# A change to a kernel

A Trainium2 kernel in Tile. Each change is traced through the code before it is run; then its result is given, and at the end why.

## The inputs

From the reference program:

~~~python
D_MODEL = 1024
BATCH = 1
SEQ = 512
DEPTH = 1
DA_HEADS = 8
DA_DK = 64
DA_DV = 2 * DA_DK
Q_BLOCK = 128
ML_HEADS = 4
ML_DK = 128
ML_DV = 256
ML_CHUNK = 128
CONV_K = 4
PEER_HEADS = 8
PEER_TOPK = 16
N_KEYS = 128
N_EXPERTS = N_KEYS * N_KEYS
PEER_DKEY = 128
PEER_CHUNK = 128
DA_QK_W = DA_HEADS * 2 * DA_DK
DA_V_W = DA_HEADS * DA_DV
ML_QK_W = ML_HEADS * ML_DK
ML_V_W = ML_HEADS * ML_DV
IN_SIZES = (DA_QK_W, DA_QK_W, DA_V_W, ML_QK_W, ML_QK_W, ML_V_W, ML_V_W,
            ML_HEADS, ML_HEADS, D_MODEL, D_MODEL)
IN_W = sum(IN_SIZES)
ALPHA = (2 * DEPTH) ** 0.25
BETA = (8 * DEPTH) ** -0.25
LN_EPS = 1e-5
kernel_name = "hybrid_diffattn_mlstm_peer_deepnorm_adaln"
_drawn_inputs = setup_inputs
def setup_inputs(seed: int = 0) -> dict:
    key = jax.random.key(seed)
    ks = jax.random.split(key, 26)
    f32 = jnp.float32
    nrm = lambda k, shape, s: jax.random.normal(k, shape, f32) * s
    gain = lambda k, shape: 1.0 + 0.02 * jax.random.normal(k, shape, f32)
    b_if = jnp.stack([0.1 * jax.random.normal(ks[4], (DEPTH, ML_HEADS), f32),
                      jnp.linspace(3.0, 6.0, ML_HEADS, dtype=f32)[None, :]
                      + 0.1 * jax.random.normal(ks[5], (DEPTH, ML_HEADS), f32)], axis=1)
    return {
        "x": nrm(ks[0], (BATCH, SEQ, D_MODEL), 1.0),
        "c": nrm(ks[1], (BATCH, D_MODEL), 1.0),
        "w_ada": nrm(ks[2], (DEPTH, D_MODEL, 6 * D_MODEL), 0.5 * D_MODEL ** -0.5),
        "b_ada": nrm(ks[3], (DEPTH, 6 * D_MODEL), 0.02),
        "w_in": nrm(ks[6], (DEPTH, D_MODEL, IN_W), D_MODEL ** -0.5),
        "b_if": b_if,
        "conv_w": nrm(ks[7], (DEPTH, CONV_K, 2 * ML_QK_W), CONV_K ** -0.5),
        "conv_b": nrm(ks[8], (DEPTH, 2 * ML_QK_W), 0.02),
        "da_lambda": nrm(ks[9], (DEPTH, 4, DA_DK), 0.1),
        "da_subln_g": gain(ks[10], (DEPTH, DA_DV)),
        "ml_norm_g": gain(ks[11], (DEPTH, ML_V_W)),
        "w_br_attn": nrm(ks[12], (DEPTH, DA_V_W, D_MODEL), BETA * DA_V_W ** -0.5),
        "w_br_mlstm": nrm(ks[13], (DEPTH, ML_V_W, D_MODEL), BETA * ML_V_W ** -0.5),
        "w_out": nrm(ks[14], (DEPTH, D_MODEL, D_MODEL), BETA * D_MODEL ** -0.5),
        "ln1_g": gain(ks[15], (DEPTH, D_MODEL)),
        "ln1_b": nrm(ks[16], (DEPTH, D_MODEL), 0.02),
        "peer_wq": nrm(ks[17], (DEPTH, D_MODEL, PEER_HEADS * PEER_DKEY), D_MODEL ** -0.5),
        "peer_keys": nrm(ks[18], (DEPTH, 2, N_KEYS, PEER_DKEY // 2), (PEER_DKEY // 2) ** -0.5),
        "peer_u": nrm(ks[19], (DEPTH, N_EXPERTS, D_MODEL), D_MODEL ** -0.5),
        "peer_v": nrm(ks[20], (DEPTH, N_EXPERTS, D_MODEL), BETA * PEER_HEADS ** -0.5),
        "ln2_g": gain(ks[21], (DEPTH, D_MODEL)),
        "ln2_b": nrm(ks[22], (DEPTH, D_MODEL), 0.02),
    }
def setup_inputs(seed=0):
    import zlib
    import numpy as np
    out = dict(_drawn_inputs(seed))
    spreads = {}
    factors = {'b_ada': 8.0,
     'b_if': 3.12,
     'conv_w': 5.294,
     'conv_b': 64.0,
     'da_lambda': 8.0,
     'da_subln_g': 61.728,
     'ml_norm_g': 64.0,
     'ln1_g': 7.963,
     'ln1_b': 7.982,
     'ln2_g': 7.468,
     'ln2_b': 7.748,
     'peer_wq': 4.786,
     'peer_keys': 4.757,
     'peer_u': 5.278,
     'peer_v': 4.678}
    for name, (base, spread) in spreads.items():
        noise = np.random.default_rng([zlib.crc32(name.encode()), seed]).standard_normal(out[name].shape)
        drawn = base * np.exp(spread * noise) if base else spread * noise
        out[name] = __import__('jax').numpy.asarray(drawn.astype(out[name].dtype))
    for name, factor in factors.items():
        out[name] = (out[name] * factor).astype(out[name].dtype)
    return out
~~~

## The kernel

This version passes the check below. Parts that the changes do not touch are left out, as marked.

~~~python
import numpy as np
import concourse.bacc as _bacc
import concourse.bass as bass
import concourse.tile as _tile
from concourse import mybir
from concourse.bass_utils import run_bass_kernel_spmd as _run
F32 = mybir.dt.float32
F16 = mybir.dt.float16
BF16 = mybir.dt.bfloat16
U32 = mybir.dt.uint32
AF = mybir.ActivationFunctionType
ALU = mybir.AluOpType
AX = mybir.AxisListType
PSUM = bass.MemoryType.PSUM
DRAM = bass.MemoryType.DRAM
D = 1024
T = 512
NT = 4
NJ = 8
HA = 8
HM = 4
ALPHA = 2.0 ** 0.25
EPS = 1e-5
NEG = -1.0e30
S_ACT = 16.0
S_W = 256.0
S_U = 64.0
S_V = 16.0
S_G = 4096.0
S_AT = 32768.0
S_Y = 4.0
S_WT = 4.0
Z = 1.0 / (S_ACT * S_W)
N1 = 72
OGN = [3, 3, 7, 7]
FILL_A = 2000
FILL_B = 2560
FILL_E = 6000
FILL_M = 1280
FILL_G = 640
FILL_S = 4700
FILL_R = 1600
FILL_H = 7000
DBG = {}
class Ordered:
    def __init__(self, tc):
        self.tc, self.prev = tc, None
    def _link(self, r):
        i = r.ins
        if self.prev is not None:
            self.tc.add_manual_dep(
                i, self.prev.name,
                mybir.DependencyInfo(mybir.DependencyClass.NoSync, mybir.DependencyReason.DATA),
                reason="order")
        self.prev = i
    def matmul(self, *a, **k):
        self._link(self.tc.nc.tensor.matmul(*a, **k))
    def transpose(self, *a, **k):
        self._link(self.tc.nc.tensor.transpose(*a, **k))
def body(tc, x, c, w_ada, b_ada, wz, wif, b_if, conv_w, conv_b, lam, subg, mlg,
         wba, wbm, wout, ln1g, ln1b, wq, keys, u, v, ln2g, ln2b, out):
    nc = tc.nc
    V, A, G = nc.vector, nc.scalar, nc.gpsimd
    pool = tc.tile_pool
    P = Ordered(tc)
    def dump(name, ap):
        if name in DBG:
            nc.sync.dma_start(DBG[name], ap)
    with pool(name="cst", bufs=1) as cst, pool(name="wts", bufs=1) as wts, \
            pool(name="keep", bufs=1) as keep, pool(name="bg", bufs=1) as bg, \
            pool(name="wk", bufs=1) as wk, pool(name="dr", bufs=1, space=DRAM) as dr, \
            pool(name="ps", bufs=1, space=PSUM) as psp:
        def big(shape, dt, name):
            return bg.tile(shape, dt, name=name, tag="big", bufs=4)
        def t4(name, shape=(128, 1024), dt=F32):
            return wk.tile(list(shape), dt, name=name, tag="t4", bufs=4)
        def t2(name, shape=(128, T), dt=F32):
            return wk.tile(list(shape), dt, name=name, tag="t2", bufs=6)
        def small(name, n, bufs=4, dt=F32):
            return wk.tile([128, n], dt, name=name, tag=name, bufs=bufs)
        def ps_mm():
            return psp.tile([128, 512], F32, name="mm", tag="mm", bufs=2)
        def ps_s():
            return psp.tile([128, 512], F32, name="s", tag="s", bufs=3)
        def ps_tr():
            return psp.tile([128, 4, 128], F32, name="tr", tag="tr", bufs=2)
        def ps_o():
            return psp.tile([128, 512], F32, name="o", tag="o", bufs=1)
        jp = cst.tile([128, 128], F32, name="jp")
        G.iota(jp, pattern=[[1, 128]], base=0, channel_multiplier=-1,
               allow_small_or_imprecise_dtypes=True)
        ident = cst.tile([128, 128], F32, name="ident")
        V.tensor_scalar(ident, jp, 0.0, None, op0=ALU.is_equal)
        identb = cst.tile([128, 128], BF16, name="identb")
        V.tensor_scalar(identb, jp, 0.0, None, op0=ALU.is_equal)
        tri = cst.tile([128, 128], F32, name="tri")
        V.tensor_scalar(tri, jp, 0.0, None, op0=ALU.is_ge)
        negT = cst.tile([128, 128], F32, name="negT")
        V.tensor_scalar(negT, jp, 0.0, NEG, op0=ALU.is_lt, op1=ALU.mult)
        negm = cst.tile([128, 128], BF16, name="negm")
        V.tensor_scalar(negm, jp, 0.0, NEG, op0=ALU.is_gt, op1=ALU.mult)
        ones = cst.tile([128, 128], F32, name="ones")
        V.memset(ones, 1.0)
        mhalf = cst.tile([128, 16], F32, name="mhalf")
        V.memset(mhalf, -0.5)
        def rsqrt(o, i):
            G.tensor_tensor(o, i, mhalf[:, :i.shape[1]], op=ALU.pow)
        def split(hi, lo, src, scale):
            A.activation(hi, src, AF.Copy, scale=scale)
            V.scalar_tensor_tensor(lo, src, scale, hi, op0=ALU.mult, op1=ALU.subtract)
        def load_w(piece, scale, cols=None):
            raw = wts.tile([128, 1024], F32, name="raw", tag="raw", bufs=3)
            nc.sync.dma_start(raw, piece)
            if cols is not None:
                V.tensor_mul(raw, raw, cols)
            hi = wts.tile([128, 1024], F16, name="whi", tag="whi", bufs=8)
            lo = wts.tile([128, 1024], F16, name="wlo", tag="wlo", bufs=8)
            split(hi, lo, raw, scale)
            return hi, lo
        def mm3_one(ps, op, first, last):
            ah, al, bh, bl = op
            P.matmul(ps, ah, bh, start=first, stop=False)
            P.matmul(ps, ah, bl, start=False, stop=False)
            P.matmul(ps, al, bh, start=False, stop=last)
        def mm3(ps, ops):
            n = len(ops)
            for i, op in enumerate(ops):
                mm3_one(ps, op, i == 0, i == n - 1)
        def mm3_gen(ps, ops):
            n = len(ops)
            for i, op in enumerate(ops):
                mm3_one(ps, op, i == 0, i == n - 1)
                yield 3 * op[2].shape[-1] / 2.4
        class Filler:
            def __init__(self):
                self.q = []
                self.done = set()
            def add(self, key, gen):
                self.q.append((key, gen))
            def step(self):
                while self.q:
                    key, g = self.q[0]
                    r = next(g, None)
                    if r is not None:
                        return r
                    self.done.add(key)
                    self.q.pop(0)
                return None
            def run(self, ns):
                while ns > 0:
                    r = self.step()
                    if r is None:
                        return
                    ns -= r
            def need(self, key):
                while key not in self.done:
                    if self.step() is None:
                        assert key in self.done, key
            def drain(self):
                while self.step() is not None:
                    pass
        F = Filler()
        def ln_stats(xt):
            st = wk.tile([128, 2, 6], F32, name="bst", tag="bst", bufs=2)
            for k in range(2):
                V.bn_stats(st[:, k], xt[:, k * 512:(k + 1) * 512])
            mv = small("mv", 2)
            V.bn_aggr(mv, st)
            ve = small("ve", 1)
            V.tensor_scalar(ve, mv[:, 1:2], EPS, None, op0=ALU.add)
            rs = small("rs", 1)
            rsqrt(rs, ve)
            return mv[:, 0:1], rs
        def normed(o, xt):
            mu, rs = ln_stats(xt)
            V.tensor_scalar(o, xt, mu, rs, op0=ALU.subtract, op1=ALU.mult)
        def ln_affine(o, xt, g, b):
            mu, rs = ln_stats(xt)
            V.scalar_tensor_tensor(o, xt, mu, g, op0=ALU.subtract, op1=ALU.mult)
            V.scalar_tensor_tensor(o, o, rs, b, op0=ALU.mult, op1=ALU.add)
        def normed_act(o, xt):
            mu, rs = ln_stats(xt)
            nb = small("nb", 1)
            V.scalar_tensor_tensor(nb, mu, -1.0, rs, op0=ALU.mult, op1=ALU.mult)
            A.activation(o, xt, AF.Identity, scale=rs, bias=nb)
        def zops(w, a, lo=0, hi=T):
            return [(w[0][:, j * 128:(j + 1) * 128], w[1][:, j * 128:(j + 1) * 128],
                     a[:, 0, j, lo:hi], a[:, 1, j, lo:hi]) for j in range(NJ)]
        def tok_op(a, w, j, t):
            ts = slice(t * 128, (t + 1) * 128)
            cs = slice((j % 2) * 512, (j % 2 + 1) * 512)
            return (a[:, 0, j, ts], a[:, 1, j, ts], w[j // 2][0][:, cs], w[j // 2][1][:, cs])
        cb = t4("cb")
        nc.sync.dma_start(cb, c.to_broadcast([128, 1024]))
        nx = big([128, NT, 1024], F32, "nx")
        for t in range(NT):
            nc.sync.dma_start(nx[:, t], x[t * 128:(t + 1) * 128])
        badac = cst.tile([128, 48], F32, name="badac")
        nc.sync.dma_start(badac, b_ada)
        def mod_cols(k, name, plus):
            return (cst.tile([128, 8], F32, name="mr" + name),
                    cst.tile([128, 8], F32, name="mc" + name), k, plus)
        def mod_col(m, j, w=None):
            raw_, o, k, plus = m
            if w is None:
                w = wts.tile([128, 1024], F32, name="wad", tag="raw", bufs=3)
            nc.sync.dma_start(w, w_ada[8 * k + j])
            V.scalar_tensor_tensor(w, w, 0.5, silc, op0=ALU.mult, op1=ALU.mult,
                                   accum_out=raw_[:, j:j + 1])
            V.scalar_tensor_tensor(o[:, j:j + 1], raw_[:, j:j + 1], plus,
                                   badac[:, 8 * k + j:8 * k + j + 1], op0=ALU.add, op1=ALU.add)
# ... lines 212 to 217 left out
        def mod_apply(hT, j, ps, sc, sh, lo=0, hi=T):
            f = t2("hf")
            n = hi - lo
            A.activation(f[:, :n], ps, AF.Identity, scale=sc[1][:, j:j + 1], bias=sh[1][:, j:j + 1])
            split(hT[:, 0, j, lo:hi], hT[:, 1, j, lo:hi], f[:, :n], S_ACT)
        def gate_row(m, r):
            for hf in range(2):
                ps = ps_tr()
                for j in range(4):
                    P.transpose(ps[:, j], m[1][:, 4 * hf + j:4 * hf + j + 1].to_broadcast([128, 128]),
                                ident)
                A.activation(r[:, hf * 512:(hf + 1) * 512], ps.rearrange("p a b -> p (a b)"), AF.Copy)
        with pool(name="fr", bufs=1) as fr:
            silc = fr.tile([128, 1024], F32, name="silc")
# ... lines 232 to 236 left out
            vA = keep.tile([128, 2, NT, 1024], F16, name="vA", tag="kA")
            def ev_v(t, b, ps):
                s = slice(b * 512, (b + 1) * 512)
                split(vA[:, 0, t, s], vA[:, 1, t, s], ps, Z * S_ACT)
# ... lines 241 to 243 left out
            def first_j(j):
                for (b, t), ps in zip(first, fps):
                    mm3_one(ps, tok_op(h1T, wv[b], j, t), j == 0, j == NJ - 1)
            for j in range(NJ):
# ... lines 248 to 255 left out
                if j % 2 == 0:
                    for b in range(2):
                        wv[b].append(load_w(wz[4 * b + j // 2], S_W))
                if j > 0:
                    first_j(j - 1)
# ... lines 261 to 263 left out
            dump("h1T", h1T)
            lamr = t2("lamr", (128, 256))
            nc.sync.dma_start(lamr, lam.to_broadcast([128, 256]))
            lsc = small("lsc", 64, 1)
            ld = cst.tile([128, 8], F32, name="ld")
# ... lines 269 to 276 left out
            ikl = cst.tile([128, 1], F32, name="ikl")
            V.tensor_scalar(ikl, ld[:, 5:6], 1.0, 512.0, op0=ALU.add, op1=ALU.mult)
            alf = cst.tile([128, 2], F32, name="alf")
            V.reciprocal(alf[:, 0:1], ikl)
            V.tensor_mul(alf[:, 1:2], ld[:, 4:5], alf[:, 0:1])
            sg = cst.tile([128, 1], F32, name="sg")
# ... lines 283 to 286 left out
            wifs = cst.tile([128, 2, 8, 8], F16, name="wifs")
            split(wifs[:, 0], wifs[:, 1], wifr.rearrange("p (a b) -> p a b", a=8), S_W)
            bifr = cst.tile([128, 8], F32, name="bifr")
            nc.sync.dma_start(bifr, b_if.to_broadcast([128, 8]))
            cw = cst.tile([128, 8, 4], F32, name="cw")
            nc.sync.dma_start(cw, conv_w)
            V.tensor_scalar(cw, cw, Z, None, op0=ALU.mult)
            cbi = cst.tile([128, 8], F32, name="cbi")
            nc.sync.dma_start(cbi, conv_b)
            mg = cst.tile([128, 8], F32, name="mg")
            nc.sync.dma_start(mg, mlg)
            V.tensor_scalar(mg, mg, 0.5 * S_Y, None, op0=ALU.mult)
            def tok_group(w, t, b, evict):
                ps = ps_mm()
                yield from mm3_gen(ps, [tok_op(h1T, w, j, t) for j in range(NJ)])
                evict(t, b, ps)
            def tok_block(p0, b, evict):
                w = [load_w(wz[p0 + 4 * b + k], S_W) for k in range(4)]
                for t in range(NT):
                    yield from tok_group(w, t, b, evict)
            def col_group(piece, evict):
                ps = ps_mm()
                yield from mm3_gen(ps, zops(load_w(piece, S_W), h1T))
                evict(ps)
            yaT = big([128, 2, HA, T], F16, "yaT")
            Q, K = {}, {}
            def ev_qk(dst, h, nm):
                def f(ps):
                    t_ = fr.tile([128, 2, T], F16, name=nm, tag="qk", bufs=10)
                    split(t_[:, 0], t_[:, 1], ps, Z * S_ACT)
                    dst[h] = t_
                return f
            SCO = 1.0 / (S_AT * S_ACT)
            st_ = {}
            def at_s(h, i):
                n = 128 * (i + 1)
                qs = slice(i * 128, n)
                q, k = Q[h], K[h]
                if i == 0:
                    st_[h, "sums"] = wk.tile([128, 2, 4], F32, name="sums", tag="sums", bufs=3)
                sums = st_[h, "sums"]
                nm = small("nm", 4)
                Pm = []
                sms = []
                for m in range(2):
                    r = slice(64 * m, 64 * m + 64)
                    sm = ps_s()
                    sms.append(sm)
                    P.matmul(sm[:, :n], q[r, 0, qs], k[r, 0, :n], start=True, stop=False)
                    P.matmul(sm[:, :n], q[r, 0, qs], k[r, 1, :n], start=False, stop=False)
                    P.matmul(sm[:, :n], q[r, 1, qs], k[r, 0, :n], start=False, stop=False)
                    P.matmul(sm[:, qs], identb, negm, start=False, stop=True)
                    V.tensor_reduce(nm[:, m:m + 1], sm[:, :n], axis=AX.X, op=ALU.max, negate=True)
                V.tensor_scalar(nm[:, 2:4], nm[:, 0:2], 0.125 / 256.0, None, op0=ALU.mult)
                for m in range(2):
                    pm = t2("pm")
                    A.activation(pm[:, :n], sms[m][:, :n], AF.Exp, scale=0.125 / 256.0,
                                 bias=nm[:, 2 + m:3 + m], accum_out=sums[:, 1 - m, i:i + 1])
                    Pm.append(pm)
                cc = small("cc", 2)
                V.tensor_mul(cc, sums[:, :, i], alf)
                V.tensor_scalar(Pm[1][:, :n], Pm[1][:, :n], cc[:, 1:2], None, op0=ALU.mult)
                V.scalar_tensor_tensor(Pm[0][:, :n], Pm[0][:, :n], cc[:, 0:1], Pm[1][:, :n],
                                       op0=ALU.mult, op1=ALU.add)
                st_[h, i] = Pm[0]
            def at_t(h, i):
                a_ = st_[h, i]
                tp = ps_tr()
                for kt in range(i + 1):
                    P.transpose(tp[:, kt], a_[:, kt * 128:(kt + 1) * 128], ident)
                aT = fr.tile([128, 2, 4, 128], F16, name="aT", tag="aT", bufs=2)
                split(aT[:, 0, :i + 1], aT[:, 1, :i + 1], tp[:, :i + 1], S_AT)
                st_[h, i] = aT
            def at_v(h, i):
                if i == 0:
                    st_[h, "o"] = ps_o()
                ops, aT = st_[h, "o"], st_[h, i]
                hs = slice(h * 128, (h + 1) * 128)
                mm3(ops[:, i * 128:(i + 1) * 128],
                    [(aT[:, 0, kt], aT[:, 1, kt], vA[:, 0, kt, hs], vA[:, 1, kt, hs])
                     for kt in range(i + 1)])
                if i < NT - 1:
                    return
                ob = t2("ob", (128, 4, 128))
                A.activation(ob.rearrange("p a b -> p (a b)"), ops, AF.Copy, scale=SCO)
                sums = st_[h, "sums"]
                ss = small("ss", 16, 2)
                sq = small("sq", 128, 1, BF16)
                for k in range(NT):
                    A.activation(sq, ob[:, k], AF.Square, accum_out=ss[:, k:k + 1])
                kk, m1, rr = ss[:, 4:8], ss[:, 8:12], ss[:, 12:16]
                V.tensor_mul(rr, sums[:, 0], sums[:, 1])
                V.reciprocal(kk, rr)
                V.tensor_scalar(kk, kk, ikl, None, op0=ALU.mult)
                V.tensor_mul(m1, ss[:, 0:4], kk)
                V.tensor_mul(m1, m1, kk)
                V.tensor_scalar(m1, m1, 1.0 / 128.0, EPS, op0=ALU.mult, op1=ALU.add)
                rsqrt(rr, m1)
                V.tensor_mul(m1, rr, kk)
                for k in range(NT):
                    A.activation(ob[:, k], ob[:, k], AF.Copy, scale=m1[:, k:k + 1])
                st_[h, "ob"] = ob
            def at_y(h):
                ob = st_[h, "ob"]
                tp = ps_tr()
                for i in range(NT):
                    P.transpose(tp[:, i], ob[:, i], ident)
                tpf = tp.rearrange("p a b -> p (a b)")
                A.activation(yaT[:, 0, h], tpf, AF.Identity, scale=sg, bias=0.0)
                V.scalar_tensor_tensor(yaT[:, 1, h], tpf, sg, yaT[:, 0, h],
                                       op0=ALU.mult, op1=ALU.subtract)
            vM = keep.tile([128, 2, NT, HM, 258], F16, name="vM", tag="kB")
            V.memset(vM[:, 0, :, :, 256:257], S_ACT)
            V.memset(vM[:, 1, :, :, 256:257], 0.0)
            gt = cst.tile([128, 12, 4, 4], F32, name="gt")
            zif = cst.tile([128, 4, 8], F32, name="zif")
            ac = cst.tile([128, 4, 4, 4], F32, name="ac")
            nMT = fr.tile([4, 512], F32, name="nMT")
            ab, y_, r_, r2, s_, lf, b_, al, tmp, bL, fl = [gt[:, k] for k in range(11)]
            lff = lf.rearrange("p a b -> p (a b)")
            def gates_a():
                ps = ps_mm()
                for t in range(NT):
                    yield from mm3_gen(ps[:, 8 * t:8 * t + 8],
                                       [(h1T[:, 0, j, t * 128:(t + 1) * 128],
                                         h1T[:, 1, j, t * 128:(t + 1) * 128],
# ... lines 413 to 430 left out
            def gates_b():
                ps = ps_mm()
                P.matmul(ps[:, 0:16], tri, lff, start=True, stop=True)
                P.matmul(ps[:, 16:32], ones, lff, start=True, stop=True)
                V.tensor_copy(b_.rearrange("p a b -> p (a b)"), ps[:, 0:16])
                V.tensor_copy(bL.rearrange("p a b -> p (a b)"), ps[:, 16:32])
                V.tensor_sub(al, zif[:, :, 0:4], b_)
                for cp in range(4):
                    V.tensor_copy(ac[:, cp, cp], al[:, cp])
                    for cc in range(cp + 1, 4):
                        V.tensor_add(ac[:, cp, cc], ac[:, cp, cc - 1], bL[:, cc - 1])
                yield 100
            def gates_c():
                abT = [t2("abT", (4, 4, 128)) for _ in range(2)]
                for w_, src in ((0, al), (1, b_)):
                    ps = ps_tr()
# ... lines 447 to 449 left out
                MT = t2("MT", (4, 4, 128))
                mp = small("mp", 4, 1)
                for cc in range(4):
                    V.tensor_tensor_scan(MT[:, cc], abT[0][:, cc], abT[0][:, cc],
                                         0.0 if cc == 0 else mp[0:4, cc - 1:cc],
                                         op0=ALU.max, op1=ALU.max)
                    V.tensor_add(mp[0:4, cc:cc + 1], MT[:, cc, 127:128], abT[1][:, cc, 127:128])
                V.tensor_scalar(nMT, MT.rearrange("p a b -> p (a b)"), -1.0, None, op0=ALU.mult)
                yield 500
            def gates_d():
                ps = ps_tr()
                for cc in range(4):
                    P.transpose(ps[:, cc, 0:4], nMT[:, cc * 128:(cc + 1) * 128], ident[0:4, 0:4])
                V.tensor_sub(fl, ps[:, :, 0:4], b_)
                V.tensor_scalar(fl, fl, 88.0, None, op0=ALU.min)
                A.activation(fl, fl, AF.Exp)
                yield 200
            def ev_vm(t, b, ps):
                pv = ps.rearrange("p (a b) -> p a b", a=2)
                split(vM[:, 0, t, 2 * b:2 * b + 2, 0:256], vM[:, 1, t, 2 * b:2 * b + 2, 0:256], pv,
                      Z * S_ACT)
            OG = []
            def ev_o(t, b, ps):
                if not OG:
                    OG.append(big([128, NT, 1024], F32, "og"))
                s = slice(b * 512, (b + 1) * 512)
                A.activation(OG[0][:, t, s], ps, AF.Tanh, scale=0.5 * Z)
                V.tensor_scalar(OG[0][:, t, s], OG[0][:, t, s], 1.0, None, op0=ALU.add)
            MQ, MK, MQK = {}, {}, []
            def ev_conv(dst, h, ch, nm):
                def f(ps):
                    a_ = t2("cva")
                    A.activation(a_, ps, AF.Identity, scale=cw[:, ch, 3:4], bias=cbi[:, ch:ch + 1])
                    for d in (1, 2, 3):
                        V.scalar_tensor_tensor(a_[:, d:], ps[:, :T - d], cw[:, ch, 3 - d:4 - d],
                                               a_[:, d:], op0=ALU.mult, op1=ALU.add)
                    th = t2("cvt")
                    A.activation(th, a_, AF.Tanh, scale=0.5)
                    V.scalar_tensor_tensor(a_, th, 1.0, a_, op0=ALU.add, op1=ALU.mult)
                    if not MQK:
                        MQK.append(big([128, 8, 2, T], F16, "mqk"))
                    t_ = MQK[0][:, ch]
                    split(t_[:, 0], t_[:, 1], a_, 0.5 * S_ACT)
                    dst[h] = t_
                return f
            PTs, NUM, YT, YB = {}, {}, {}, {}
            def ml_m(h):
                nM = ps_tr().rearrange("p a b -> p (a b)")
                P.matmul(nM, ident[0:4, h:h + 1].to_broadcast([4, 128]), nMT, start=True, stop=True)
                Es = []
                for cp in range(4):
                    E = t2("E")
                    V.scalar_tensor_tensor(E[:, :128], nM[:, cp * 128:(cp + 1) * 128],
                                           ac[:, cp, cp, h:h + 1], negT, op0=ALU.add, op1=ALU.add)
                    A.activation(E[:, :128], E[:, :128], AF.Exp)
                    for cc in range(cp + 1, 4):
                        A.activation(E[:, (cc - cp) * 128:(cc - cp + 1) * 128],
                                     nM[:, cc * 128:(cc + 1) * 128], AF.Exp,
                                     bias=ac[:, cp, cc, h:h + 1])
                    Es.append(E)
                PTs[h] = Es
            def ml_s(h, cp):
                q, k = MQ[h], MK[h]
                E = PTs[h][cp]
                n = 128 * (4 - cp)
                sm = ps_s()
                cs = slice(cp * 128, (cp + 1) * 128)
                mm3(sm[:, :n], [(k[:, 0, cs], k[:, 1, cs], q[:, 0, cp * 128:], q[:, 1, cp * 128:])])
                V.scalar_tensor_tensor(E[:, :n], sm[:, :n], 128.0 ** -0.5 / (S_ACT * S_ACT * 16.0),
                                       E[:, :n], op0=ALU.mult, op1=ALU.mult)
                pt = fr.tile([128, 2, T], F16, name="PT", tag="qk", bufs=10)
                split(pt[:, 0, :n], pt[:, 1, :n], E[:, :n], 1.0)
                PTs[h][cp] = pt
            def ml_v(h, cc):
                PT = PTs[h]
                num = ps_s()
                mm3(num[:, :257], [(PT[cp][:, 0, (cc - cp) * 128:(cc - cp + 1) * 128],
                                    PT[cp][:, 1, (cc - cp) * 128:(cc - cp + 1) * 128],
                                    vM[:, 0, cp, h, :257], vM[:, 1, cp, h, :257])
                                   for cp in range(cc + 1)])
                if cc == 0:
                    YB[h] = (t4("ymb", (128, 4, 256)), wk.tile([128, 6, 4], F32, name="q4", tag="q4",
                                                              bufs=2))
                yb, q4 = YB[h]
                A.activation(yb[:, cc], num[:, :256], AF.Copy)
                A.activation(q4[:, 1, cc:cc + 1], num[:, 256:257], AF.Abs)
                sq = small("sqm", 256, 1, BF16)
                A.activation(sq, yb[:, cc], AF.Square, accum_out=q4[:, 0, cc:cc + 1])
                if cc < 3:
                    return
                V.tensor_max(q4[:, 1], q4[:, 1], fl[:, :, h])
                V.reciprocal(q4[:, 2], q4[:, 1])
                V.tensor_mul(q4[:, 3], q4[:, 0], q4[:, 2])
                V.tensor_mul(q4[:, 3], q4[:, 3], q4[:, 2])
                V.tensor_scalar(q4[:, 3], q4[:, 3], 1.0 / 256.0, EPS, op0=ALU.mult, op1=ALU.add)
                rsqrt(q4[:, 4], q4[:, 3])
                V.tensor_mul(q4[:, 5], q4[:, 4], q4[:, 2])
                for k in range(4):
                    V.scalar_tensor_tensor(yb[:, k], yb[:, k], q4[:, 5, k:k + 1],
                                           OG[0][:, k, h * 256:(h + 1) * 256],
                                           op0=ALU.mult, op1=ALU.mult)
            ymTl = []
            def ml_y(h):
                if not ymTl:
                    ymTl.append(keep.tile([128, 2, 8, T], F16, name="ymT", tag="kA"))
                ymT = ymTl[0]
                for s in range(2):
                    e = 2 * h + s
                    yt = ps_tr()
                    for cc in range(4):
                        P.transpose(yt[:, cc], YB[h][0][:, cc, s * 128:(s + 1) * 128], ident)
                    tpf = yt.rearrange("p a b -> p (a b)")
                    A.activation(ymT[:, 0, e], tpf, AF.Identity, scale=mg[:, e:e + 1], bias=0.0)
                    V.scalar_tensor_tensor(ymT[:, 1, e], tpf, mg[:, e:e + 1], ymT[:, 0, e],
                                           op0=ALU.mult, op1=ALU.subtract)
            yTl = []
            gsave = {}
            def merge_gate(j, br):
                def f(ps):
                    g_ = t4("gg", (128, T))
                    A.activation(g_, ps, AF.Tanh, scale=0.5 * Z)
                    gsave[j, br] = g_
                return col_group(wz[48 + 2 * j + br], f)
            def merge_br(j, br):
                w_, src = ((wba, yaT), (wbm, ymTl[0] if ymTl else None))[br]
                ps = ps_s()
                yield from mm3_gen(ps, zops(load_w(w_[j], S_W), src))
                g_ = gsave[j, br]
                V.scalar_tensor_tensor(g_, g_, 1.0, ps, op0=ALU.add, op1=ALU.mult)
                if br == 1:
                    if not yTl:
                        yTl.append(big([128, 2, NJ, T], F16, "yT"))
                    acc = gsave[j, 0]
                    V.tensor_add(acc, acc, g_)
                    split(yTl[0][:, 0, j], yTl[0][:, 1, j], acc, 0.5 / S_W)
            def rest_of_v():
                for t in (2, 3):
                    yield from tok_group(wv[1], t, 1, ev_v)
            cur = {"n": 0, "w": None}
            def next_tok(p0, evict):
                n = cur["n"] % 8
                cur["n"] += 1
                b, t = divmod(n, 4)
                if t == 0:
                    cur["w"] = [load_w(wz[p0 + 4 * b + k], S_W) for k in range(4)]
                yield from tok_group(cur["w"], t, b, evict)
            F.add("v", rest_of_v())
            extra = []
            for m in range(HM):
                extra.append(("vm", next_tok(24, ev_vm)))
                extra.append((("mq", m), col_group(wz[40 + 2 * m], ev_conv(MQ, m, m, "mq"))))
                extra.append(("vm", next_tok(24, ev_vm)))
                extra.append((("mk", m), col_group(wz[41 + 2 * m], ev_conv(MK, m, 4 + m, "mk"))))
            gates = {0: gates_a, 1: gates_b, 2: gates_c, 3: gates_d}
            for h in range(HA):
                F.add(("q", h), col_group(wz[8 + 2 * h], ev_qk(Q, h, "q")))
                F.add(("k", h), col_group(wz[9 + 2 * h], ev_qk(K, h, "k")))
                if h in gates:
                    F.add("g", gates[h]())
                if h > 0:
                    for e in extra[2 * h - 2:2 * h]:
                        F.add(*e)
            for e in extra[14:]:
                F.add(*e)
            for g in range(8):
                F.add(("og", g), next_tok(32, ev_o))
            F.add("m", merge_gate(0, 0))
            F.add("m", merge_br(0, 0))
            F.add("m", merge_gate(0, 1))
            F.need(("k", 0))
            F.run(FILL_A)
            steps = [(h, i) for h in range(HA) for i in range(NT)]
            for n in range(len(steps) + 6):
                if n < len(steps):
                    h, i = steps[n]
                    F.need(("k", h))
                    at_s(h, i)
                F.run(FILL_B)
                if 0 <= n - 2 < len(steps):
                    at_t(*steps[n - 2])
                F.run(FILL_B)
                if 0 <= n - 3 < len(steps):
                    at_v(*steps[n - 3])
                m = n - 5
                if 0 <= m < len(steps) and steps[m][1] == NT - 1:
                    at_y(steps[m][0])
            dump("yaT", yaT)
            ml_m(0)
            F.run(FILL_E)
            for h in range(HM + 1):
                if h < HM:
                    for cp in range(4):
                        ml_s(h, cp)
                        F.run(FILL_M)
                    if h + 1 < HM:
                        ml_m(h + 1)
                if h > 0:
                    F.need(("og", OGN[h - 1]))
                    for cc in range(4):
                        ml_v(h - 1, cc)
                        F.run(FILL_M)
                if h > 1:
                    ml_y(h - 2)
            dump("zif", zif)
            F.drain()
            ml_y(HM - 1)
            dump("ymT", ymTl[0])
            for j in range(NJ):
                if j > 0:
                    F.add("m", merge_gate(j, 0))
                    F.add("m", merge_br(j, 0))
                    F.add("m", merge_gate(j, 1))
                F.add("m", merge_br(j, 1))
                for m in (gt1, sc2, sh2, gt2):
                    mod_col(m, j)
                F.drain()
            yT = yTl[0]
            dump("yT", yT)
            rows = big([128, 3, 1024], F32, "rows")
            g1r, lg, lb = rows[:, 0], rows[:, 1], rows[:, 2]
            nc.sync.dma_start(lg, ln1g.to_broadcast([128, 1024]))
            nc.sync.dma_start(lb, ln1b.to_broadcast([128, 1024]))
            ax1 = keep.tile([128, NT, 1024], F32, name="ax1", tag="kA")
            h2T = keep.tile([128, 2, NJ, T], F16, name="h2T", tag="kB")
            wo = [load_w(wout[k], S_W) for k in range(8)]
            n2 = big([128, NT, 1024], F32, "n2")
            def out_tile(t):
                xt = t4("xt2")
                nc.sync.dma_start(xt, x[t * 128:(t + 1) * 128])
                pre = t4("pre")
                for b in range(2):
                    s = slice(b * 512, (b + 1) * 512)
                    ps = ps_mm()
                    yield from mm3_gen(ps, [tok_op(yT, wo[4 * b:4 * b + 4], j, t)
                                            for j in range(NJ)])
                    if t == 0 and b == 0:
                        gate_row(gt1, g1r)
                    V.scalar_tensor_tensor(pre[:, s], ps, 1.0 / (S_Y * S_W), g1r[:, s],
                                           op0=ALU.mult, op1=ALU.mult)
                    V.scalar_tensor_tensor(pre[:, s], xt[:, s], ALPHA, pre[:, s],
                                           op0=ALU.mult, op1=ALU.add)
                ln_affine(pre, pre, lg, lb)
                normed(n2[:, t], pre)
                A.activation(ax1[:, t], pre, AF.Copy, scale=ALPHA)
            def h2_part(t0, t1, ns):
                for j in range(NJ):
                    ps = ps_tr()
                    for t in range(t0, t1):
                        P.transpose(ps[:, t], n2[:, t, j * 128:(j + 1) * 128], ident)
                    mod_apply(h2T, j, ps[:, t0:t1].rearrange("p a b -> p (a b)"), sc2, sh2,
                              t0 * 128, t1 * 128)
                    F.run(ns)
                F.drain()
            early = []
            def q_first(h):
                w = load_w(wq[h], S_W)
                ps = ps_mm() if h < 2 else ps_s()
                early.append((w, ps))
                yield from mm3_gen(ps[:, :256], zops(w, h2T, 0, 256))
            def q_more(h, t):
                w, ps = early[h]
                ts = slice(t * 128, (t + 1) * 128)
                yield from mm3_gen(ps[:, ts], zops(w, h2T, t * 128, (t + 1) * 128))
            qT = big([128, 8, 2, T], F16, "qT")
            for t in range(NT):
                F.add(("out", t), out_tile(t))
                if t < 3:
                    F.drain()
                else:
                    F.run(3000)
                    h2_part(0, 2, 900)
            dump("ax1", ax1)
            for h in range(4):
                F.add("q", q_first(h))
            F.run(3000)
            h2_part(2, 3, 900)
            for h in range(4):
                F.add("q", q_more(h, 2))
            h2_part(3, 4, 640)
            for h in range(4):
                F.add("q", q_more(h, 3))
            F.drain()
            dump("h2T", h2T)
            for h in range(8):
                if h < 4:
                    ps = early[h][1]
                else:
                    ps = ps_mm()
                    mm3(ps, zops(load_w(wq[h], S_W), h2T))
                split(qT[:, h, 0], qT[:, h, 1], ps, Z * S_ACT)
        actd = dr.tile([N1 // 2, 128, 2 * T], F32, name="actd")
        gd = dr.tile([16, 128, T, 8], F32, name="gd")
        RU = 1.0 / (S_ACT * S_U)
        def u_gen(i2, dst):
            ps = ps_mm()
            yield from mm3_gen(ps, zops(load_w(u[i2], S_U), h2T))
            A.activation(dst, ps, AF.Gelu, scale=RU)
        with pool(name="rt", bufs=1) as rt:
            def rtile(name, shape, dt=F32, bufs=2):
                return rt.tile(shape, dt, name=name, tag=name, bufs=bufs)
            iot = rtile("iot", [128, 128, 16], F16, 1)
            G.iota(iot, pattern=[[1, 128], [0, 16]], base=0, channel_multiplier=0,
                   allow_small_or_imprecise_dtypes=True)
            iob = cst.tile([128, 128], F16, name="iob")
            G.iota(iob, pattern=[[1, 128]], base=0, channel_multiplier=0,
                   allow_small_or_imprecise_dtypes=True)
            ij = cst.tile([128, 16, 16], F16, name="ij")
            G.iota(ij, pattern=[[1, 16], [0, 16]], base=0, channel_multiplier=0,
# ... lines 758 to 760 left out
            kT = cst.tile([128, 2, 128], F16, name="kT")
            split(kT[:, 0], kT[:, 1], kr, S_ACT)
            def u_pair(k):
                a = t4("ast", (128, 2, T))
                for i in range(2):
                    yield from u_gen(2 * k + i, a[:, i])
                nc.scalar.dma_start(actd[k], a.rearrange("p a b -> p (a b)"))
            for k in range(N1 // 2):
                F.add(("u", k), u_pair(k))
            def top16(vals, idx, src, work):
                V.max(vals[:, 0:8], src)
                V.max_index(idx[:, 0:8], vals[:, 0:8], src)
                V.match_replace(work, vals[:, 0:8], src, imm_value=-3.0e38)
                V.max(vals[:, 8:16], work)
                V.max_index(idx[:, 8:16], vals[:, 8:16], work)
            SB = {}
            def scores(t, hq, p):
                ts = slice(t * 128, (t + 1) * 128)
                r = slice(64 * p, 64 * p + 64)
                ps = ps_s()
                for k in range(4):
                    h = 4 * hq + k
                    mm3(ps[:, k * 128:(k + 1) * 128], [(qT[r, h, 0, ts], qT[r, h, 1, ts],
                                                       kT[r, 0], kT[r, 1])])
                sb = t2("sb", (128, 4, 128))
                A.activation(sb, ps.rearrange("p (a b) -> p a b", a=4), AF.Copy,
                             scale=1.0 / (S_ACT * S_ACT))
                SB[t, hq, p] = sb
            banks = [(hq, p) for hq in range(2) for p in range(2)]
            def route(t):
                sv = rtile("sv", [128, 16, 16])
                si = rtile("si", [128, 16, 16], U32)
                for n, (hq, p) in enumerate(banks):
# ... lines 794 to 798 left out
                    for k in range(4):
                        w_ = rtile("tw", [128, 128])
                        e = 8 * hq + 2 * k + p
                        top16(sv[:, e], si[:, e], sb[:, k], w_)
                    yield FILL_S
                cv = rtile("cv", [128, 8, 16])
                ci = rtile("ci", [128, 8, 16], U32)
                for h in range(8):
                    cd = t2("cd", (128, 16, 16))
                    V.tensor_tensor(cd, sv[:, 2 * h, :, None].to_broadcast([128, 16, 16]),
                                    sv[:, 2 * h + 1, None, :].to_broadcast([128, 16, 16]), op=ALU.add)
                    cw_ = t2("cw_", (128, 256))
                    top16(cv[:, h], ci[:, h], cd.rearrange("p a b -> p (a b)"), cw_)
                    if h % 2:
                        yield FILL_S
                gk = rtile("gk", [128, 8, 16])
                V.tensor_sub(gk, cv, cv[:, :, 0:1].to_broadcast([128, 8, 16]))
# ... lines 816 to 826 left out
                for m in range(2):
                    sib = t4("sib", (128, 8, 16, 16), F16)
                    A.activation(sib, si[:, m::2, :, None].to_broadcast([128, 8, 16, 16]), AF.Copy)
                    oh = t4("oh", (128, 8, 16, 16), F16)
                    V.tensor_tensor(oh, ij[:, None].to_broadcast([128, 8, 16, 16]),
                                    prf[:, m, :, None, :].to_broadcast([128, 8, 16, 16]),
# ... lines 833 to 836 left out
                    V.tensor_add(ii[:, m], oh[:, :, 0], oh[:, :, 1])
                    yield FILL_S
                if t == 0:
                    dump("ii", ii)
                    dump("gk", gk)
                if t + 1 < NT:
                    scores(t + 1, 0, 0)
                yield 1000
                ps = ps_tr()
                for k, src in enumerate((ii[:, 0], ii[:, 1], gk)):
# ... lines 847 to 851 left out
                for g in range(9):
                    nxt = None
                    if g < 8:
# ... lines 855 to 858 left out
                        B = oh[:, 2].rearrange("p (t i) -> p t i", t=16)
# ... lines 860 to 869 left out
                    if pend is not None:
# ... lines 871 to 873 left out
                        for q4 in range(4):
# ... lines 875 to 879 left out
                            A.activation(st[:, :, 4 * q4:4 * q4 + 4, :],
                                         ps.rearrange("p t (b e) -> p b t e", b=16), AF.Copy,
                                         scale=1.0 / S_G)
                            F.run(FILL_G)
                        t0 = t * 128 + 16 * pg
                        nc.scalar.dma_start(gd[:, :, t0:t0 + 16, :].rearrange("b p t e -> p b t e"), st)
                    pend = nxt
                    yield FILL_R if g else FILL_H
            stg = [big([128, 4096], F32, "gstage")]
            for t in range(NT):
                for ns in route(t):
                    F.run(ns)
            F.drain()
        with pool(name="vp", bufs=1) as vp:
            acc = big([128, NT, 1024], F32, "acc")
            RV = 1.0 / (S_WT * S_V)
            order = list(range(N1 // 4, 32)) + list(range(N1 // 4))
            AT, GB = {}, {}
            def u_round(q_):
                at = vp.tile([128, 4, T], F32, name="at", tag="at", bufs=2)
                AT[q_] = at
                if q_ < N1 // 4:
                    for k in range(2):
                        nc.sync.dma_start(at[:, 2 * k:2 * k + 2].rearrange("p a b -> p (a b)"),
                                          actd[2 * q_ + k])
                else:
                    for i in range(4):
                        for _ in u_gen(4 * q_ + i, at[:, i]):
                            pass
            def v_round(q_, first, last):
# ... lines 910 to 917 left out
                for i in range(4):
                    V.tensor_tensor(at[:, i], at[:, i], gt_[:, :, 4 * (q_ % 2) + i], op=ALU.mult)
                    w = vp.tile([128, 2, T], F16, name="w", tag="w", bufs=6)
                    split(w[:, 0], w[:, 1], at[:, i], S_WT)
                    ops.append((w, load_w(v[4 * q_ + i], S_V, g2r if last else None)))
                for t in range(NT):
                    ts = slice(t * 128, (t + 1) * 128)
                    for b in range(2):
# ... lines 926 to 929 left out
                        if first:
                            A.activation(acc[:, t, s], ps, AF.Copy, scale=RV)
                        else:
                            V.scalar_tensor_tensor(acc[:, t, s], ps, RV, acc[:, t, s],
                                                   op0=ALU.mult, op1=ALU.add)
                    if last:
                        o = t4("fo")
                        ln_affine(o, acc[:, t], lg, lb)
                        nc.sync.dma_start(out[0, t * 128:(t + 1) * 128], o)
# ... lines 939 to 953 left out
def layout(x, c, w_ada, b_ada, w_in, b_if, conv_w, conv_b, da_lambda, da_subln_g, ml_norm_g,
# ... lines 955 to 957 left out
    def colT(w):
        n = w.shape[1] // 128
        return a(w.reshape(8, 128, n, 128).transpose(2, 1, 0, 3).reshape(n, 128, 1024))
    def colB(w):
        n = w.shape[1] // 512
        return a(w.reshape(4, 2, 128, n, 512).transpose(3, 0, 2, 1, 4).reshape(4 * n, 128, 1024))
    w = np.asarray(w_in)[0]
    qT, kT = colT(w[:, 0:1024]), colT(w[:, 1024:2048])
    mq, mk = colT(w[:, 3072:3584]), colT(w[:, 3584:4096])
    ga, gm = colT(w[:, 6152:7176]), colT(w[:, 7176:8200])
    inter = lambda p, q: np.stack([p, q], axis=1).reshape(-1, 128, 1024)
    wz = np.concatenate([colB(w[:, 2048:3072]), inter(qT, kT), colB(w[:, 4096:5120]),
                         colB(w[:, 5120:6144]), inter(mq, mk), inter(ga, gm)])
    u = np.asarray(peer_u)[0].reshape(128, 128, 8, 128)
    v = np.asarray(peer_v)[0].reshape(128, 128, 1024)
    keys = np.asarray(peer_keys)[0]
    return [
        a(np.asarray(x)[0]), a(c),
        a(np.asarray(w_ada)[0].T.reshape(48, 128, 1024)),
        a(np.asarray(b_ada)[0].reshape(48, 128).T),
        a(wz),
        a(w[:, 6144:6152].reshape(8, 128, 8).transpose(1, 0, 2).reshape(128, 64)),
        a(np.asarray(b_if)[0].reshape(1, 8)),
# ... lines 981 to 994 left out
_NAMES = ["x", "c", "w_ada", "b_ada", "wz", "wif", "b_if", "conv_w", "conv_b", "lam", "subg",
          "mlg", "wba", "wbm", "wout", "ln1g", "ln1b", "wq", "keys", "u", "v", "ln2g", "ln2b"]
def kernel(**inputs):
    arrs = layout(**inputs)
    nc = _bacc.Bacc("TRN2", target_bir_lowering=False, num_devices=1)
    aps = [nc.dram_tensor(f"in_{n}_dram", t.shape, mybir.dt.from_np(t.dtype),
                          kind="ExternalInput").ap() for n, t in zip(_NAMES, arrs)]
    out = nc.dram_tensor("out_0_dram", (1, T, D), F32, kind="ExternalOutput").ap()
    with _tile.TileContext(nc) as tc:
        body(tc, *aps, out)
    r = _run(nc, [{f"in_{n}_dram": t for n, t in zip(_NAMES, arrs)}], core_ids=[0])
    return r.results[0]["out_0_dram"]
~~~

## The check

Each version is built for the chip and then run in the instruction-level simulator with its race detector on. The run must end, and the outputs must be finite and agree with the reference within bounds. A version can fail by a data race, a semaphore race, a deadlock, NaN or inf, wrong values, a read of memory that it has not written, or a refusal by the build. The simulator fills memory that was never written with NaN and refuses most reads of bytes that still belong to an earlier tile. Tile gives a tile its slot at its first write; tiles of one tag take their slots in the order in which the code first writes them, while other ready work may be reordered; a deadlock over slots is found when the kernel is built. The race detector takes semaphore waits and drains, with what follows from them, as order. Queue order serves between TensorE's matmuls and transposes, except in the row-tile case below; on another engine it does not order a compute instruction's write after an earlier compute instruction's read, whatever the distance. It also counts as data races, when nothing orders them, two engines on one PSUM bank and 32-partition quadrant, reads included; two matmuls from different row tiles of one tiling mode into one bank and quadrant; and two Pool instructions in which different Q7 cores both read or both write the same 16 partitions, the cores being counted from each operand's start partition. A wait on an engine's compute instruction covers its earlier compute instructions. Most reads of SBUF or PSUM bytes last written under another tensor's name are refused, padding included.

## Change 1, to the kernel above

~~~diff
--- before.py
+++ after.py
@@ -34,7 +34,8 @@
 N1 = 72
 OGN = [3, 3, 7, 7]
 FILL_A = 2000
-FILL_B = 2560
+FILL_B = 3280
+ML0 = 15
 FILL_E = 6000
 FILL_M = 1280
 FILL_G = 640
@@ -566,7 +567,7 @@
             gsave = {}
             def merge_gate(j, br):
                 def f(ps):
-                    g_ = t4("gg", (128, T))
+                    g_ = t2("gg")
                     A.activation(g_, ps, AF.Tanh, scale=0.5 * Z)
                     gsave[j, br] = g_
                 return col_group(wz[48 + 2 * j + br], f)
@@ -594,62 +595,72 @@
                     cur["w"] = [load_w(wz[p0 + 4 * b + k], S_W) for k in range(4)]
                 yield from tok_group(cur["w"], t, b, evict)
             F.add("v", rest_of_v())
-            extra = []
-            for m in range(HM):
-                extra.append(("vm", next_tok(24, ev_vm)))
-                extra.append((("mq", m), col_group(wz[40 + 2 * m], ev_conv(MQ, m, m, "mq"))))
-                extra.append(("vm", next_tok(24, ev_vm)))
-                extra.append((("mk", m), col_group(wz[41 + 2 * m], ev_conv(MK, m, 4 + m, "mk"))))
+            conv = [[(("mq", m), col_group(wz[40 + 2 * m], ev_conv(MQ, m, m, "mq"))),
+                     (("mk", m), col_group(wz[41 + 2 * m], ev_conv(MK, m, 4 + m, "mk")))]
+                    for m in range(HM)]
+            ogs = [(("og", g), next_tok(32, ev_o)) for g in range(8)]
+            extra = ([("vm", next_tok(24, ev_vm)) for _ in range(8)] + conv[0] + ogs[:4] + conv[1]
+                     + conv[2] + ogs[4:] + conv[3])
             gates = {0: gates_a, 1: gates_b, 2: gates_c, 3: gates_d}
             for h in range(HA):
                 F.add(("q", h), col_group(wz[8 + 2 * h], ev_qk(Q, h, "q")))
                 F.add(("k", h), col_group(wz[9 + 2 * h], ev_qk(K, h, "k")))
                 if h in gates:
-                    F.add("g", gates[h]())
+                    F.add("g%d" % h, gates[h]())
                 if h > 0:
-                    for e in extra[2 * h - 2:2 * h]:
+                    for e in extra[3 * h - 3:3 * h]:
                         F.add(*e)
-            for e in extra[14:]:
+            for e in extra[21:]:
                 F.add(*e)
-            for g in range(8):
-                F.add(("og", g), next_tok(32, ev_o))
             F.add("m", merge_gate(0, 0))
             F.add("m", merge_br(0, 0))
             F.add("m", merge_gate(0, 1))
+            def ml_items():
+                F.need("g3")
+                ml_m(0)
+                yield
+                for h in range(HM + 1):
+                    if h < HM:
+                        F.need(("mk", h))
+                        for cp in range(4):
+                            ml_s(h, cp)
+                            yield
+                        if h + 1 < HM:
+                            ml_m(h + 1)
+                            yield
+                    if h > 0:
+                        F.need(("og", OGN[h - 1]))
+                        for cc in range(4):
+                            ml_v(h - 1, cc)
+                            yield
             F.need(("k", 0))
             F.run(FILL_A)
             steps = [(h, i) for h in range(HA) for i in range(NT)]
+            ml = ml_items()
             for n in range(len(steps) + 6):
                 if n < len(steps):
                     h, i = steps[n]
                     F.need(("k", h))
                     at_s(h, i)
                 F.run(FILL_B)
+                if n >= ML0:
+                    next(ml, None)
                 if 0 <= n - 2 < len(steps):
                     at_t(*steps[n - 2])
                 F.run(FILL_B)
+                if n >= ML0:
+                    next(ml, None)
                 if 0 <= n - 3 < len(steps):
                     at_v(*steps[n - 3])
                 m = n - 5
                 if 0 <= m < len(steps) and steps[m][1] == NT - 1:
                     at_y(steps[m][0])
             dump("yaT", yaT)
-            ml_m(0)
-            F.run(FILL_E)
-            for h in range(HM + 1):
-                if h < HM:
-                    for cp in range(4):
-                        ml_s(h, cp)
-                        F.run(FILL_M)
-                    if h + 1 < HM:
-                        ml_m(h + 1)
-                if h > 0:
-                    F.need(("og", OGN[h - 1]))
-                    for cc in range(4):
-                        ml_v(h - 1, cc)
-                        F.run(FILL_M)
-                if h > 1:
-                    ml_y(h - 2)
+            for _ in ml:
+                F.run(FILL_M)
+            for h in range(HM):
+                ml_y(h)
+                F.run(FILL_M)
             dump("zif", zif)
             F.drain()
             ml_y(HM - 1)
~~~

### Trace

1. The hunks, in order.
 - Constants: `FILL_B` goes from 2560 to 3280, and `ML0 = 15` is new.
 - `merge_gate`: `g_` moves from tag "t4" (4 slots) to tag "t2" (6 slots).
 - `extra` is rebuilt: 8 "vm", `conv[0]`, og0-3, `conv[1]`, `conv[2]`, og4-7, `conv[3]`. Three items follow each head instead of two, and the gate keys become "g0".."g3".
 - `ml_items()` wraps `ml_m`, `ml_s` and `ml_v` as a generator. It uses tags "t2" (E), "qk" (PT), "tr", "s" and "t4".
 - The attention loop calls `next(ml, None)` twice per trip from n = 15.
 - After the loop come the rest of `ml`, then `ml_y(0..3)`. The old `ml_y(HM - 1)` after `F.drain()` stays.

2. `ml_y(3)` now runs twice. It transposes `YB[3][0]` and writes the same slices of `ymT` with the same values, under the same name. `ymT` shares tag "kA" with `vA`, whose last reader is `at_v` inside the loop, before any `ml_y`. This closes: the second call only repeats work.

3. Can `merge_br(0, 0)` read `yaT` before `at_y(7)` writes it? It sits last but one in the filler queue. One 512-wide group costs 8 × 3 × 512 / 2.4 = 5120 ns and a trip spends 6560, about 1.28 groups. The queue after k0 holds 14 q/k groups, 24 extras and the gates, so about 38 × 5120 + 1120 ≈ 195,700 ns. The budget through n = 37 is 2000 + 38 × 6560 ≈ 251,000 ns. The filler can therefore reach the merge items near n = 30, while `at_y(7)` is at n = 36. This is a second suspicion, a read of `yaT` heads not yet written. It is kept, and the earlier trips are followed first.

4. Order of the `ml` items from n = 15 (a = first call of a trip, b = second):
 - 15a `ml_m(0)`; 15b to 17a `ml_s(0,0..3)`.
 - 17b `ml_m(1)`; 18a `F.need(("mk", 1))` then `ml_s(1,0)`.
 In a trip the order is `at_s(n)`, fill, a, `at_t(n-2)`, fill, b, `at_v(n-3)`, `at_y`.

5. Tag "t2" has `bufs=6`. Its users are `pm`, `ob`, `E`, `cva`, `cvt` and others. `Pm[0]` of step n lives until `at_t(n)`, two trips later; `Pm[1]` dies inside `at_s(n)`. Each `E` lives from `ml_m(h)` until the split in `ml_s(h, cp)`. The old code ran `ml_m` after the attention loop, so E and `pm` never met.

6. First trip, 15a. Live are pm(13), pm(14), pm(15) and `ob` of head 2 (written at n = 14, read by `at_y` at n = 16). Does asking for four E on top, eight in all, lock? E0 and E1 take free slots. E2 takes pm(13)'s slot after `at_t(13)`: the `nM` matmul ahead of it on TensorE does not wait for E, and `nM` holds one of two "tr" slots, leaving one for `tp`. E3 takes E0's slot after `ml_s(0,0)`, provided mk0 is already there. Work from after k0 to the end of mk0 is 18 groups, 92,160 ns, plus gates of about 1120 (`gates_a` and `gates_c` are partly left out). The budget by 15a is 2000 + 15 × 6560 + 3280 = 103,680. So mk0 is there and this trip gets through.

7. Trip 16: `pm` of step 16 waits for E1, freed by `ml_s(0,1)`, and for pm(14), freed by `at_t(14)`. The two `sm` of `at_s(16)` hold two of three "s" slots and `ml_s(0,1)` takes the third. It moves on. `ob` of head 2 is freed by `at_y(2)`, E2 at 16b, E3 at 17a.

8. Trip 17: `at_t(15)` frees pm(15) before 17b. Then `ml_m(1)` writes four new E. Live in "t2" now: pm(16), pm(17) and E(1,0) to E(1,3). That is 6 of 6. `ob` of head 3 is not yet written; `at_v(15)` comes at the end of n = 18.

9. Trip 18: `at_s(18)` writes `pm = t2("pm")`, the next "t2" tile in code order. Who can free a slot?
 - pm(16): the transposes of `at_t(16)`, after 18a.
 - pm(17): `at_t(17)`, in trip 19.
 - E(1,cp): `ml_s(1,cp)`, from 18a on.
 So everything hangs on 18a getting done on TensorE, or on its successors there.

10. What does 18a need? `ml_s(1,0)` multiplies `MK[1]` by `MQ[1]`, written by `ev_conv`: `a_ = t2("cva")`, `th = t2("cvt")`, then `split(t_[:, 0], t_[:, 1], a_, 0.5 * S_ACT)`. Was mk1 evicted before `at_s(18)`? The queue after mk0 is og0, og1, q5, k5, og2, og3, mq1, q6, k6, mk1: `extra[12:15]` is og2, og3, mq1 and `extra[15:18]` starts with mk1. The budget by 18a is 2000 + 18 × 6560 + 3280 = 123,360; less about 93,000 leaves 30,000, or 5.9 groups. The filler stands in og3. Were the gates free, that would be 6.1 groups, at the start of mq1. The unseen gate lines cannot close a gap of about four groups. So mk1 is traced by `F.need(("mk", 1))`, after `at_s(18)`, and its `cva` comes after both pm(18) in tag order.

11. The cycle then:
 - pm(18) waits for a slot of pm(16), pm(17) or E(1,·).
 - E(1,0) is freed only after `ml_s(1,0)`, which needs `MK[1]`.
 - `MK[1]` needs `cva` of mk1, which takes its slot after pm(18).
 - pm(16) is freed by `at_t(16)`, whose transposes `Ordered._link` puts after the matmuls of `ml_s(1,0)`.
 Could other ready work break it? `_link` adds `add_manual_dep` from each TensorE instruction to the one before, so the transposes cannot overtake. The E tiles of later `cp` use the same `MK[1]`. Nothing else holds a "t2" slot. The cycle is closed.

12. The "mm" tag (2 slots) does not alter this: mq1 sits in one slot, q6, k6 and mk1 pass through the other. Tag "qk" is just full at 18a: four PT of head 0 and Q, K of heads 4, 5, 6 make 10 of 10. `ml_s(1,0)` asks for an eleventh, a further squeeze on the same path.

13. Weighing. The slot cycle of step 11 is found when the kernel is built, before any simulated read such as that of step 3 could be met. It rests on printed lines: six "t2" slots, four E, two live `pm`, the forced mk1, and the TensorE order. The forecast is a deadlock over slots around n = 18, with the early `yaT` read as the next candidate if the scheduler escaped it.

Verdict before the run: it deadlocks (chance of passing: 4 in 100).

### Result

The version deadlocked.

~~~text
DeadlockException: Deadlock detected!
Tile pm_2546 (needed by I-2547, InstActivation from kernel.py::344) is waiting for a slot of tag 't2' of pool 'wk' (bufs=6); all of that tag's slots are held by E_2505, E_2511, E_2516, E_2520, pm_2313, pm_2433.
Tile whi_3252 (needed by I-3254, InstActivation from kernel.py::110) is waiting for a slot of tag 'whi' (without tag= or offset=, a tile's tag is its name) of pool 'wts' (bufs=8); all of that tag's slots are held by whi_2601, whi_2717, whi_2772, whi_2841, whi_2946, whi_2952, whi_2958, whi_2964.
Tile raw_3488 (needed by I-3489, InstDMACopy from kernel.py::114) is waiting for a slot of tag 'raw' (without tag= or offset=, a tile's tag is its name) of pool 'wts' (bufs=3); all of that tag's slots are held by raw_3250, raw_3326, raw_3437.
If the tiles on a line above must be live at the same time, raise bufs= for their tag or give some of them another tag.
  line 1014, in kernel: with _tile.TileContext(nc) as tc:
~~~

## Trying a fix

Step 11 found it: pm_2546 is the step-18 `pm`, E_2505, E_2511, E_2516 and E_2520 are head 1's four E, and pm_2313 and pm_2433 are the two waiting `pm`. Building one E per `ml_s`, running `ml_v(h)` before the next head, and queueing merges after attention cures the tags.

~~~diff
--- before.py
+++ after.py
@@ -495,22 +495,19 @@
                 return f
             PTs, NUM, YT, YB = {}, {}, {}, {}
-            def ml_m(h):
+            def ml_m(h, cp):
                 nM = ps_tr().rearrange("p a b -> p (a b)")
                 P.matmul(nM, ident[0:4, h:h + 1].to_broadcast([4, 128]), nMT, start=True, stop=True)
-                Es = []
-                for cp in range(4):
-                    E = t2("E")
-                    V.scalar_tensor_tensor(E[:, :128], nM[:, cp * 128:(cp + 1) * 128],
-                                           ac[:, cp, cp, h:h + 1], negT, op0=ALU.add, op1=ALU.add)
-                    A.activation(E[:, :128], E[:, :128], AF.Exp)
-                    for cc in range(cp + 1, 4):
-                        A.activation(E[:, (cc - cp) * 128:(cc - cp + 1) * 128],
-                                     nM[:, cc * 128:(cc + 1) * 128], AF.Exp,
-                                     bias=ac[:, cp, cc, h:h + 1])
-                    Es.append(E)
-                PTs[h] = Es
+                E = t2("E")
+                V.scalar_tensor_tensor(E[:, :128], nM[:, cp * 128:(cp + 1) * 128],
+                                       ac[:, cp, cp, h:h + 1], negT, op0=ALU.add, op1=ALU.add)
+                A.activation(E[:, :128], E[:, :128], AF.Exp)
+                for cc in range(cp + 1, 4):
+                    A.activation(E[:, (cc - cp) * 128:(cc - cp + 1) * 128],
+                                 nM[:, cc * 128:(cc + 1) * 128], AF.Exp,
+                                 bias=ac[:, cp, cc, h:h + 1])
+                return E
             def ml_s(h, cp):
                 q, k = MQ[h], MK[h]
-                E = PTs[h][cp]
+                E = ml_m(h, cp)
                 n = 128 * (4 - cp)
                 sm = ps_s()
@@ -521,5 +518,5 @@
                 pt = fr.tile([128, 2, T], F16, name="PT", tag="qk", bufs=10)
                 split(pt[:, 0, :n], pt[:, 1, :n], E[:, :n], 1.0)
-                PTs[h][cp] = pt
+                PTs.setdefault(h, {})[cp] = pt
             def ml_v(h, cc):
                 PT = PTs[h]
@@ -613,25 +610,15 @@
             for e in extra[21:]:
                 F.add(*e)
-            F.add("m", merge_gate(0, 0))
-            F.add("m", merge_br(0, 0))
-            F.add("m", merge_gate(0, 1))
             def ml_items():
                 F.need("g3")
-                ml_m(0)
-                yield
-                for h in range(HM + 1):
-                    if h < HM:
-                        F.need(("mk", h))
-                        for cp in range(4):
-                            ml_s(h, cp)
-                            yield
-                        if h + 1 < HM:
-                            ml_m(h + 1)
-                            yield
-                    if h > 0:
-                        F.need(("og", OGN[h - 1]))
-                        for cc in range(4):
-                            ml_v(h - 1, cc)
-                            yield
+                for h in range(HM):
+                    F.need(("mk", h))
+                    for cp in range(4):
+                        ml_s(h, cp)
+                        yield
+                    F.need(("og", OGN[h]))
+                    for cc in range(4):
+                        ml_v(h, cc)
+                        yield
             F.need(("k", 0))
             F.run(FILL_A)
@@ -657,4 +644,7 @@
                     at_y(steps[m][0])
             dump("yaT", yaT)
+            F.add("m", merge_gate(0, 0))
+            F.add("m", merge_br(0, 0))
+            F.add("m", merge_gate(0, 1))
             for _ in ml:
                 F.run(FILL_M)
~~~

From trip 15 on, "t2" peaks at six: three `pm`, one `ob`, and `cva` with `cvt`; one E fits where those two are absent. "qk" peaks at ten: three heads of Q and K plus four PT. `yaT` is complete before `merge_br(0, 0)`. No SBUF or PSUM is added. The risks are the exactly full tags, left-out gate lines and the four `nM` matmuls per head, which only repeat the same value. Chance of passing: 85 in 100.

The patched version passed the check.

The run confirms that the patch builds and passes; it was not run on a chip. It cures the fault and keeps the interleaving. It gives up the merges as filler inside the attention loop, and `nM` is now built four times a head. No hunk was tested alone. The phrase "the two waiting `pm`" in the paragraph above the patch is false: those two hold slots, and `pm_2546` waits. The repeated `ml_y(HM - 1)` remains to be removed.

## Why change 1 failed

The rule is a count in code order: once the slots of a tag are full, a tile gets one only if an earlier tile of the tag can be released by work that does not itself wait, directly or through other work, for this tile or for a later tile of the tag. It follows from Tile's tag order together with the chain that `P._link` lays on TensorE. Before the change no `pm` was live when `ml_m` wrote its four E, so E, `cva` and `cvt` never exceeded the six slots.

On a chip. The build stops while the instructions are being ordered, so no program exists and nothing reaches a chip.

The trace in hindsight. The forecast before the run was right. Steps 8, 9 and 11 decided it.

Step 3, "a trip spends 6560, about 1.28 groups", is false: `run` overshoots, so 3280 buys six 640 ns steps, normally 3840 ns, giving twelve steps or 1.5 groups a trip.

Step 10, "The filler stands in og3", is false: the ids put all matmuls of k6 before `at_s(18)`, and six of mk1's eight steps before 18a. Its "gap of about four groups" is two steps, which `F.need(("mk", 1))` still forces after `at_s(18)`.

Step 12, "mq1 sits in one slot", is false: mq1 had been evicted; mk1 holds one.

Step 3's early `yaT` read stands for the failing version, and sooner than reckoned: `merge_br(0, 0)` follows 39 groups, or 312 steps, which twelve steps a trip pass well before `at_y(7)` at n = 36. No run reached it. The patched version lacks it, because the three merge items join the queue only after the loop. It also avoids the "qk" squeeze of step 12, since `ml_v(h)` frees head h's PT before the next head asks for any; no run tested whether that squeeze alone would lock.

To carry over. When work is interleaved into a loop that shares a slot tag, list the live tiles at every write to that tag in which the old and the new work meet, not only at the first: here the first head's E got through and the second head's did not. Where the slots are full, check that at least one release can happen without the waiting tile and without any tile that takes its slot after it. Count filler in whole steps, since `run` overshoots its budget.
